# A change to a kernel

A Trainium2 kernel in raw Bass. Each change is traced through the code before it is run; then its result is given, and at the end why.

## The inputs

From the reference program:

~~~python
D_MODEL = 1024
BATCH = 1
SEQ = 4096
DEPTH = 1
DEC_BATCH = 8
DEC_SEQ = 16
PAST_LEN = 1024
CHUNK = 64
PLE_DIM = 256
H_A = 8
DK = 64
DV = 64
W_A = H_A * DV
QKV_A = 2 * H_A * DK + H_A * DV
CONV_W = 4
H_B = 8
D_B = 64
W_B = H_B * D_B
LEFT_CHUNKS = 8
BAND_PAST = LEFT_CHUNKS * CHUNK
MAX_REL = 128
N_REL = 2 * MAX_REL + 1
D_MIX = W_A + W_B
SPLIT_SIZES = (QKV_A, H_A, H_A, W_A, W_B, W_B, W_B, W_B)
D_PROJ = sum(SPLIT_SIZES)
EPS = 1e-6
kernel_name = 'hybrid_gdn_chunkband_streaming_step'
_drawn_inputs = setup_inputs
def setup_inputs(seed: int = 0) -> dict:
    key = jax.random.key(seed)
    ks = jax.random.split(key, 24)
    f32 = jnp.float32
    def nrm(k, shape, s):
        return jax.random.normal(k, shape, f32) * s
    wc = min(BAND_PAST, PAST_LEN)
    dt = jnp.exp(jax.random.uniform(ks[12], (DEPTH, H_A), f32, math.log(1e-3), math.log(1e-1)))
    return {
        'x_prompt': nrm(ks[0], (BATCH, SEQ, D_MODEL), 1.0),
        'x_sample': nrm(ks[1], (DEC_BATCH, DEC_SEQ, D_MODEL), 1.0),
        'state_conv': nrm(ks[2], (DEPTH, DEC_BATCH, CONV_W - 1, QKV_A), 1.0),
        'state_gdn': nrm(ks[3], (DEPTH, DEC_BATCH, H_A, DK, DV), 0.3),
        'cache_k': nrm(ks[4], (DEPTH, DEC_BATCH, wc, H_B, D_B), 1.0),
        'cache_v': nrm(ks[5], (DEPTH, DEC_BATCH, wc, H_B, D_B), 1.0),
        'p_prompt': nrm(ks[6], (DEPTH, BATCH, SEQ, PLE_DIM), 1.0),
        'p_sample': nrm(ks[7], (DEPTH, DEC_BATCH, DEC_SEQ, PLE_DIM), 1.0),
        'ln_g': 1.0 + nrm(ks[8], (DEPTH, D_MODEL), 0.05),
        'w_in': nrm(ks[9], (DEPTH, D_MODEL, D_PROJ), D_MODEL ** -0.5),
        'conv_w': nrm(ks[10], (DEPTH, CONV_W, QKV_A), CONV_W ** -0.5),
        'a_log': jnp.log(jax.random.uniform(ks[11], (DEPTH, H_A), f32, 1.0, 16.0)),
        'dt_bias': dt + jnp.log(-jnp.expm1(-dt)),
        'gdn_norm_g': 1.0 + nrm(ks[13], (DEPTH, DV), 0.05),
        'q_norm_g': 1.0 + nrm(ks[14], (DEPTH, D_B), 0.05),
        'k_norm_g': 1.0 + nrm(ks[15], (DEPTH, D_B), 0.05),
        'rel_bias': nrm(ks[16], (DEPTH, H_B, N_REL), 0.5),
        'w_out': nrm(ks[17], (DEPTH, D_MIX, D_MODEL), D_MIX ** -0.5),
        'w_ple_proj': nrm(ks[18], (DEPTH, PLE_DIM, D_MODEL), PLE_DIM ** -0.5),
        'ple_norm_g': 1.0 + nrm(ks[19], (DEPTH, D_MODEL), 0.05),
        'w_ple_gate': nrm(ks[20], (DEPTH, D_MODEL, D_MODEL), D_MODEL ** -0.5),
    }
def setup_inputs(seed=0):
    import zlib
    import numpy as np
    out = dict(_drawn_inputs(seed))
    spreads = {}
    factors = {'cache_k': 2.782,
     'gdn_norm_g': 3.034,
     'q_norm_g': 8.0,
     'rel_bias': 5.279,
     'ple_norm_g': 3.501}
    for name, (base, spread) in spreads.items():
        noise = np.random.default_rng([zlib.crc32(name.encode()), seed]).standard_normal(out[name].shape)
        drawn = base * np.exp(spread * noise) if base else spread * noise
        out[name] = jnp.asarray(drawn.astype(out[name].dtype))
    for name, factor in factors.items():
        out[name] = (out[name] * factor).astype(out[name].dtype)
    return out
~~~

## The kernel

This version passes the check below. Parts that the changes do not touch are left out, as marked.

~~~python
from contextlib import ExitStack
import concourse.bass as bass
import numpy as np
from concourse import mybir
F32 = mybir.dt.float32
F32R = mybir.dt.float32r
ACT = mybir.ActivationFunctionType
ALU = mybir.AluOpType
AX = mybir.AxisListType
P = 128
EPS = 1e-6
class Phase:
# ... lines 13 to 15 left out
    def sb(self, name, shape, dt=F32):
        return self.stack.enter_context(self.nc.sbuf_tensor(name, shape, dt))
    def ps(self, name, shape, dt=F32):
        return self.stack.enter_context(self.nc.psum_tensor(name, shape, dt))
    def sem(self, name):
        self.sems.append(self.nc.alloc_semaphore(name=name))
        return self.sems[-1]
# ... lines 23 to 25 left out
def waits_apart(eng, met, waits):
    regs = [(sem, value if isinstance(value, int) else eng.to_reg(value)) for sem, value in waits]
    eng.wait_ge(*met)
    for sem, value in regs:
        if not isinstance(value, int) or value > 0:
            eng.wait_ge(sem, value)
# ... lines 32 to 34 left out
def identity(eng, tile, filled):
    eng.memset(tile[:, :], 0.0).then_inc(filled, 1)
    eng.wait_ge(filled, 1)
    eng.affine_select(out=tile[:, :], in_=tile[:, :], compare_op=ALU.not_equal, fill=1.0, base=0,
                      pattern=[[-1, P]], channel_multiplier=1).then_inc(filled, 1)
def matmul3(nc, out, x_hi, x_lo, w_hi, w_lo, first, last):
    nc.tensor.matmul(out, x_hi, w_hi, start=first, stop=False)
    nc.tensor.matmul(out, x_hi, w_lo, start=False, stop=False)
    return nc.tensor.matmul(out, x_lo, w_hi, start=False, stop=last)
def load_weight(sp, k, stages, rows, there, lo_ok):
    if k >= len(stages):
        sp.wait_ge(lo_ok, k - len(stages) + 1)
    sp.dma_start(stages[k % len(stages)], rows).then_inc(there[k], 16)
def weight_hi(e, k, stages, hi, there, hi_ok):
    e.wait_ge(there[k], 16)
    e.activation(hi[k], stages[k % len(stages)], ACT.Copy).then_inc(hi_ok, 1)
def weight_lo(v, k, stages, hi, lo, hi_ok, lo_ok):
    v.wait_ge(hi_ok, k + 1)
    v.tensor_tensor(lo[k], stages[k % len(stages)], hi[k].bitcast(F32), ALU.subtract).then_inc(lo_ok, 1)
def project_a(nc, d, s):
    D, KT, QKV = s.D, s.D // P, s.QKV
    BLOCKS = s.SEQ // (2 * P)
    G = QKV // P
    HA, N, HALO, TAPS = s.HA, 2 * P, s.CONVW - 1, s.CONVW
    WCOLS = QKV + 2 * HA
    with ExitStack() as stack:
        ph = Phase(nc, stack)
        w_hi = ph.sb("a_w_hi", [P, KT, WCOLS], F32R)
# ... lines 63 to 69 stand in the diff
        act = [ph.sb(f"a_act{i}", [P, G, N]) for i in range(2)]
        taps = ph.sb("a_taps", [P, TAPS, G])
        lnT = ph.sb("a_lnT", [P, KT])
        ident = ph.sb("a_ident", [P, P])
        ssq = ph.sb("a_ssq", [P, 2])
        var = ph.sb("a_var", [P, 2])
        rstd = ph.sb("a_rstd", [P, 2])
        neg_half = ph.sb("a_neg_half", [P, 2])
        dt_b = ph.sb("a_dt", [2 * HA, 1])
        alog = ph.sb("a_alog", [2 * HA, 1])
# ... lines 80 to 88 stand in the diff
        consts = ph.sem("a_consts")
        filled = ph.sem("a_filled")
        cleared = ph.sem("a_cleared")
        rated = ph.sem("a_rated")
        w_in = [ph.sem(f"a_w_in{k}") for k in range(KT)]
        w_hi_ok = ph.sem("a_w_hi_ok")
        w_lo_ok = ph.sem("a_w_lo_ok")
        x_in = [ph.sem(f"a_x_in{i}") for i in range(2)]
        ssq_ok = ph.sem("a_ssq_ok")
        var_ok = ph.sem("a_var_ok")
        rstd_ok = ph.sem("a_rstd_ok")
        scaled = ph.sem("a_scaled")
        xT_ps = ph.sem("a_xT_ps")
        full_ok = ph.sem("a_full_ok")
        hi_ok = ph.sem("a_hi_ok")
        lo_ok = ph.sem("a_lo_ok")
# ... lines 105 to 109 left out
        ab_ok = ph.sem("a_ab_ok")
        ab_v = ph.sem("a_ab_v")
        ab_s = ph.sem("a_ab_s")
# ... lines 113 to 118 stand in the diff
        stages = [x[:, 0:WCOLS] for x in flat] + [x[:, WCOLS:2 * WCOLS] for x in flat[0:2]]
        block = stack.enter_context(nc.Block())
        @block.sync
        def _(sp):
            with nc.allow_non_contiguous_dma(reason="small per-channel constants, once"):
                sp.dma_start(lnT[:, :], d.ln_g.rearrange("(k p) -> p k", p=P)).then_inc(consts, 16)
                for j in range(TAPS):
                    sp.dma_start(taps[:, j, :], d.conv_w[j, :].rearrange("(g p) -> p g", p=P)).then_inc(consts, 16)
                sp.wait_ge(cleared, 2)
                sp.dma_start(dt_b[0:HA, :], d.dt_bias.rearrange("(h o) -> h o", o=1)).then_inc(consts, 16)
                sp.dma_start(alog[0:HA, :], d.a_log.rearrange("(h o) -> h o", o=1)).then_inc(consts, 16)
            for a in range(2):
                sp.dma_start(x_raw[a][:, :], d.x_p[a * P:(a + 1) * P, :]).then_inc(x_in[a], 16)
            for k in range(KT):
                load_weight(sp, k, stages, d.w_in[k * P:(k + 1) * P, 0:WCOLS], w_in, w_lo_ok)
            for a in range(2):
                sp.wait_ge(xT_ps, a + 1)
                sp.dma_start(x_raw[a][:, :], d.x_p[N + a * P:N + (a + 1) * P, :]).then_inc(x_in[a], 16)
            def load_ahead(b, src):
# ... lines 138 to 143 stand in the diff
                sp.dma_start(d.betaT[:, bass.ds(b * N, n)], beta[HA:2 * HA, 0:n]).then_inc(ab_stored, 16)
            def store(b, par):
                sp.wait_ge(silu, G * (b + 1))
                sp.dma_start(d.qkvT[:, bass.ds(b * N, N)].rearrange("(g p) t -> p g t", p=P),
                             act[par][:, :, :]).then_inc(stored[par], 16)
                store_ab(b, N)
            with sp.Fori(0, BLOCKS // 2 - 1) as i:
# ... lines 151 to 159 stand in the diff
            store(BLOCKS - 1, 1)
            sp.wait_ge(evac, 4 + G * (BLOCKS + 1))
            sp.dma_start(d.rawT_s.rearrange("(g p) t -> p g t", p=P), raw[0][:, :, HALO:HALO + P]).then_inc(last_rows, 16)
            store_ab(BLOCKS, P)
            for par in range(2):
# ... lines 165 to 170 stand in the diff
            pool.memset(neg_half[:, :], -0.5).then_inc(filled, 1)
            pool.wait_ge(filled, 3)
            def norm(t, a):
                waits_apart(pool, (filled, 3), [(ssq_ok, t + 1)])
                pool.tensor_scalar(var[:, a:a + 1], ssq[:, a:a + 1], 1.0 / D, EPS, ALU.mult, ALU.add).then_inc(var_ok, 1)
                pool.wait_ge(var_ok, t + 1)
                pool.tensor_tensor(rstd[:, a:a + 1], var[:, a:a + 1], neg_half[:, a:a + 1], ALU.pow).then_inc(rstd_ok, 1)
            for a in range(2):
                norm(a, a)
            with pool.Fori(0, BLOCKS) as b:
# ... lines 181 to 183 left out
        def _(e):
            e.sem_inc(evac, 4)
            e.wait_ge(consts, 16 * (TAPS + 3))
            e.activation(rate[:, :], alog[:, :], ACT.Exp).then_inc(rated, 1)
            def square(t, b, a, first=False):
                e.wait_ge(x_in[a], 16 * (b + 1))
                if not first:
                    e.wait_ge(ssq_ok, t)
                e.activation(squares[:, :], x_raw[a][:, :], ACT.Square, accum_out=ssq[:, a:a + 1]).then_inc(ssq_ok, 1)
            def scale(t, a):
                e.wait_ge(rstd_ok, t + 1)
# ... lines 195 to 201 stand in the diff
            scale(1, 1)
            for k in range(KT):
                weight_hi(e, k, stages, parts_hi, w_in, w_hi_ok)
                if k == 3:
                    split_hi(0, 0, 0)
                if k == 5:
                    split_hi(1, 0, 1)
            def run_block(b, par, tail=False):
                def conv_silu(g):
                    e.wait_ge(conv, TAPS * (G * b + g + 1))
                    e.activation(act[par][:, g, :], act[par][:, g, :], ACT.Silu).then_inc(silu, 1)
                for g in range(G):
# ... lines 214 to 217 left out
                    if not tail:
# ... lines 219 to 224 left out
                        if g == 4:
                            split_hi(2 * b + 2, 1 - par, 0)
                        if g == 5:
                            square(2 * b + 3, b + 1, 1)
                        if g == 6:
                            scale(2 * b + 3, 1)
                        if g == 9:
                            split_hi(2 * b + 3, 1 - par, 1)
                if not tail:
                    conv_silu(G - 1)
                    e.wait_ge(evac, 4 + G * (b + 1))
# ... lines 236 to 241 stand in the diff
            with e.Fori(0, BLOCKS // 2) as i:
                for par in range(2):
                    run_block(2 * i + par, par)
            run_block(BLOCKS, 0, tail=True)
        @block.tensor
        def _(pe):
            pe.wait_ge(filled, 2)
            def transposes(t, a):
                pe.wait_ge(scaled, t + 1)
                after_none(pe, full_ok, t)
                for k in range(KT):
                    last = nc.tensor.transpose(psT[:, k * P:(k + 1) * P], x_raw[a][:, k * P:(k + 1) * P], ident[:, :])
                last.then_inc(xT_ps, 1)
# ... lines 255 to 275 left out
            run_block(BLOCKS, 0, tail=True)
        @block.vector
        def _(v):
# ... lines 279 to 283 left out
            v.memset(gate[:, 0:N:P], 0.0).then_inc(cleared, 1)
            v.memset(gate_s[:, 0:N:s.DECT], 0.0).then_inc(cleared, 1)
            v.sem_inc(stored[0], 16)
# ... lines 287 to 310 stand in the diff
            v.memset(raw[0][:, :, 0:HALO], 0.0).then_inc(halo_ok, 1)
            def convolve(b, i, par, g):
                v.wait_ge(evac, 4 + G * b + g + 1)
# ... lines 314 to 318 left out
                v.tensor_scalar(out, raw[par][:, g, 0:N], taps[:, 0, g:g + 1], None, ALU.mult).then_inc(conv, 1)
# ... lines 320 to 323 left out
            def decays(b, gates, n):
                at = V_AB * b
# ... lines 326 to 341 left out
                v.tensor_scalar(g_[:, :], rx[:, :], rate[:, :], -1.0, ALU.mult, ALU.mult).then_inc(ab_v, 1)
                v.wait_ge(ab_v, at + 8)
                v.wait_ge(ab_stored, 32 * (b + 1))
                v.tensor_tensor_scan(gc[:, :], gates[:, :], g_[:, :], 0.0, ALU.mult, ALU.add).then_inc(ab_v, 1)
                v.tensor_scalar(bden[:, :], en[:, :], 1.0, None, ALU.add).then_inc(ab_v, 1)
                v.wait_ge(ab_v, at + 10)
                v.reciprocal(beta[:, :], bden[:, :]).then_inc(ab_v, 1)
            v.wait_ge(rated, 1)
            with v.Fori(0, BLOCKS // 2) as i:
                for par in range(2):
                    b = 2 * i + par
# ... lines 353 to 612 stand in the diff
    R = NS * HALO
    BANK = 512
    with ExitStack() as stack:
        ph = Phase(nc, stack)
        xs = ph.sb("c_xs", [P, G, NS, HALO + TS])
        fresh = ph.sb("c_fresh", [P, G, P])
        last = ph.sb("c_last", [P, G, HALO])
# ... lines 620 to 625 left out
        ident = ph.sb("c_ident", [P, P])
# ... lines 627 to 630 left out
        filled = ph.sem("c_filled")
# ... lines 632 to 637 left out
        stored = ph.sem("c_stored")
# ... lines 639 to 657 left out
        def _(pe):
# ... lines 659 to 664 left out
            for g in range(G):
                at = slice(g % 4 * P, (g % 4 + 1) * P)
# ... lines 667 to 723 left out
def delta(nc, d, s):
    NT = s.SEQ // P
    H, C = s.HA, s.DV
    PAIRS, GH = H // 2, H // 2
    W = H * C
# ... lines 729 to 738 left out
    with ExitStack() as stack:
        ph = Phase(nc, stack)
# ... lines 741 to 743 left out
        ident = ph.sb("d_ident", [P, P])
# ... lines 745 to 751 left out
        ssq = ph.sb("d_ssq", [P, 2 * H])
        var = ph.sb("d_var", [P, 2 * H])
# ... lines 754 to 764 left out
        KT = three("KT", [P, PAIRS, P])
# ... lines 766 to 773 left out
        T = ph.sb("d_T", [P, H, P])
# ... lines 775 to 789 left out
        consts = ph.sem("d_consts")
        filled = ph.sem("d_filled")
# ... lines 792 to 844 left out
        stored = [ph.sem(f"d_stored{i}") for i in range(3)]
# ... lines 846 to 862 left out
        def _(sp):
            sp.dma_start(masks[:, :, :], d.masks[:, 0:M_LEVEL + NL, :]).then_inc(consts, 16)
            sp.dma_start(gain[:, :], d.gdn_g.partition_broadcast(P)).then_inc(consts, 16)
            def load(a, t):
                at = bass.ds(t * P, P)
# ... lines 868 to 873 left out
            def store(a):
                sp.wait_ge(v_out, a.t + 4)
                sp.dma_start(d.mixed[bass.ds(a.t * P, P), 0:W], out[a.b][:, :]).then_inc(stored[a.b], 16)
# ... lines 877 to 955 left out
        def _(e):
            e.wait_ge(cleared, 4)
            def squares(a):
# ... lines 959 to 979 left out
            def take(a, kind, lv, g):
                n = SETS.index((kind, lv, g))
                e.wait_ge(t_l, NSETS * a.t + n + 1)
                dst = T if kind == "T" else P1
                e.activation(dst[:, g * GH:(g + 1) * GH, :], ps_l[n % 4][:, :].rearrange("p (h n) -> p h n", h=GH),
                             ACT.Copy).then_inc(l_s, 1)
# ... lines 986 to 1208 left out
            def take(a, kind, lv, g):
                n = SETS.index((kind, lv, g))
                x = TT[a.b][:, g * GH:(g + 1) * GH, :]
                v.wait_ge(t_l, NSETS * a.t + n + 1)
                v.tensor_tensor(x, x, ps_l[n % 4][:, :].rearrange("p (h n) -> p h n", h=GH), ALU.subtract).then_inc(l_v, 1)
# ... lines 1214 to 1294 left out
def delta_sample(nc, d, s):
    H, C = s.HA, s.DV
    PAIRS, GH = H // 2, H // 2
    W = H * C
    NS, TS = s.DECB, s.DECT
# ... lines 1300 to 1316 left out
        ph = Phase(nc, stack)
        masks = ph.sb("e_masks", [P, M_OWN + 1, P])
        ident = ph.sb("e_ident", [P, P])
# ... lines 1320 to 1327 left out
        ssq, var, rn = (ph.sb(f"e_{k}", [P, 2 * H]) for k in ("ssq", "var", "rn"))
# ... lines 1329 to 1332 left out
        KT, QT, KS, QS = (ph.sb(f"e_{k}", [P, PAIRS, P]) for k in ("KT", "QT", "KS", "QS"))
        right = ph.sb("e_right", [P, PAIRS, 4, P])
        dd, DT, base, TT, T, P1 = (ph.sb(f"e_{k}", [P, H, P]) for k in ("dd", "DT", "base", "TT", "T", "P1"))
# ... lines 1336 to 1341 left out
        ps = [ph.ps(f"e_ps{i}", [P, 512]) for i in range(8)]
# ... lines 1343 to 1349 left out
        stored = ph.sem("e_stored")
        LOADS = 6 + NS
# ... lines 1352 to 1422 left out
            def transposes(bank, src):
                for p in range(PAIRS):
                    last = nc.tensor.transpose(ps[bank][:, p * P:(p + 1) * P], src(p), ident[:, :])
                last.then_inc(t_ok, 1)
# ... lines 1427 to 1612 left out
    H, N = s.HB, s.NREL
    with ExitStack() as stack:
        ph = Phase(nc, stack)
        ext = ph.sb("r_ext", [H, s.EXT])
        loaded, filled, stored = ph.sem("r_loaded"), ph.sem("r_filled"), ph.sem("r_stored")
# ... lines 1618 to 1631 left out
    eng.affine_select(out=tile[:, :], in_=tile[:, :], compare_op=ALU.not_equal, fill=1.0, base=1 - P,
                      pattern=[[1, P]], channel_multiplier=1).then_inc(filled, 1)
def attend(nc, d, s):
    NT = s.SEQ // P
    H, C = s.HB, s.DB
    PAIRS, W = H // 2, H * C
    BACK = s.BAND // P
    KEYS = s.BAND + P
# ... lines 1640 to 1644 left out
        ph = Phase(nc, stack)
        KT = ph.sb("f_KT", [P, PAIRS, s.SEQ])
        V = ph.sb("f_V", [P, NT, W])
# ... lines 1648 to 1661 left out
        ident = ph.sb("f_ident", [P, P])
# ... lines 1663 to 1669 left out
        consts, filled = ph.sem("f_consts"), ph.sem("f_filled")
# ... lines 1671 to 1687 left out
        stored = [ph.sem(f"f_stored{i}") for i in range(2)]
# ... lines 1689 to 1719 left out
            def store(a):
                sp.wait_ge(out_ok, a.t + 1)
                sp.dma_start(d.mixed[slice(a.t * P, (a.t + 1) * P), W:2 * W], out[a.b][:, :]).then_inc(stored[a.b], 16)
# ... lines 1723 to 1954 left out
def attend_sample(nc, d, s):
    NS, TS = s.DECB, s.DECT
    H, C = s.HB, s.DB
    PAIRS, W = H // 2, H * C
    KT, KEYS = s.BAND // P, s.BAND + TS
# ... lines 1960 to 1964 left out
        ph = Phase(nc, stack)
        rows = ph.sb("g_rows", [P, 2 * W])
# ... lines 1967 to 1987 left out
        ident, anti = ph.sb("g_ident", [P, P]), ph.sb("g_anti", [P, P])
# ... lines 1989 to 1993 left out
        consts, filled, cleared = ph.sem("g_consts"), ph.sem("g_filled"), ph.sem("g_cleared")
# ... lines 1995 to 2004 left out
        stored = ph.sem("g_stored")
# ... lines 2006 to 2016 left out
        HALF = KEYS // 2
# ... lines 2018 to 2205 left out
def combine(nc, d, s):
    D, KT = s.D, s.D // P
# ... lines 2208 to 2210 left out
    TILES = s.SEQ // P + 1
    BANK = 512
    HALVES = D // BANK
    WEIGHTS = PT + MT + KT
    LOOP = (TILES - 5) // 2
    assert (TILES - 5) % 2 == 0 and MIX == D
    with ExitStack() as stack:
        ph = Phase(nc, stack)
        w_hi = ph.sb("h_w_hi", [P, WEIGHTS, D], F32R)
        w_lo = ph.sb("h_w_lo", [P, WEIGHTS, D], F32R)
# ... lines 2221 to 2234 left out
        squares = ph.sb("h_squares", [P, D], mybir.dt.bfloat16)
        ssq, var, rstd, exponent = (ph.sb(f"h_{k}", [P, 1]) for k in ("ssq", "var", "rstd", "exponent"))
        ident = ph.sb("h_ident", [P, P])
        psT = ph.ps("h_psT", [P, D])
# ... lines 2239 to 2241 left out
        consts = ph.sem("h_consts")
        filled = ph.sem("h_filled")
        w_in = [ph.sem(f"h_w_in{k}") for k in range(WEIGHTS)]
        w_hi_ok = ph.sem("h_w_hi_ok")
        w_lo_ok = ph.sem("h_w_lo_ok")
        m_in = [ph.sem(f"h_m_in{i}") for i in range(2)]
        x_in = ph.sem("h_x_in")
# ... lines 2249 to 2256 left out
        stored = [ph.sem(f"h_stored{i}") for i in range(2)]
        parts_hi, parts_lo = ([w[:, k, :] for k in range(WEIGHTS)] for w in (w_hi, w_lo))
        stages = [y[0][:, :], y[1][:, :], e[:, :], sig[:, :]]
        def weight(k):
            if k < MT:
                return d.w_out[k * P:(k + 1) * P, :]
            if k < PT + MT:
                return d.w_ple[(k - MT) * P:(k - MT + 1) * P, :]
            return d.w_gate[(k - PT - MT) * P:(k - PT - MT + 1) * P, :]
# ... lines 2266 to 2276 left out
        def rows(prompt, sample, a):
# ... lines 2278 to 2282 left out
        def _(sp):
# ... lines 2284 to 2286 left out
            def load_x(a):
                sp.dma_start(x[:, :], rows(d.x_p, d.x_s, a)).then_inc(x_in, 16)
# ... lines 2289 to 2468 left out
def build(nc, args, outs, s, masks):
# ... lines 2470 to 2472 left out
    d.x_p, d.x_s = x_prompt[0], x_sample.rearrange("b t c -> (b t) c")
    d.ln_g, d.w_in, d.conv_w, d.a_log, d.dt_bias = ln_g[0], w_in[0], conv_w[0], a_log[0], dt_bias[0]
# ... lines 2475 to 2484 left out
    def scratch(name, shape):
        return nc.dram_tensor(name, shape, F32, kind="Internal").ap()
    T = s.SEQ + P
    d.qkvT = scratch("qkvT", [s.QKV, T])
    d.gcT = scratch("gcT", [s.HA, T])
    d.betaT = scratch("betaT", [s.HA, T])
# ... lines 2491 to 2496 stand in the diff
    d.rows_b = scratch("rows_b", [T, 5 * s.HB * s.DB])
    project_a(nc, d, s)
    project_b(nc, d, s)
# ... lines 2500 to 2508 left out
    _, s.SEQ, s.D = inputs["x_prompt"].shape
    s.DECB, s.DECT, _ = inputs["x_sample"].shape
    _, s.CONVW, s.QKV = inputs["conv_w"].shape
    s.HA = inputs["a_log"].shape[1]
    _, s.HB, s.NREL = inputs["rel_bias"].shape
    _, _, s.BAND, _, s.DB = inputs["cache_k"].shape
# ... lines 2515 to 2536 left out
~~~

## The check

Each version is built for the chip and then run in the instruction-level simulator with its race detector on. The run must end, and the outputs must be finite and agree with the reference within bounds. A version can fail by a data race, a semaphore race, a deadlock, NaN or inf, wrong values, a read of memory that it has not written, or a refusal by the build. The simulator fills memory that was never written with NaN and refuses most reads of bytes that still belong to an earlier tile.

## Change 1, to the kernel above

~~~diff
--- before.py
+++ after.py
@@ -63,7 +63,7 @@
         w_lo = ph.sb("a_w_lo", [P, KT, WCOLS], F32R)
         x_raw = [ph.sb(f"a_x{i}", [P, D]) for i in range(2)]
         squares = ph.sb("a_squares", [P, D], mybir.dt.bfloat16)
-        x_full = ph.sb("a_x_full", [P, KT, P])
+        x_full = [ph.sb(f"a_x_full{i}", [P, KT, P]) for i in range(2)]
         xT_hi = [ph.sb(f"a_xT_hi{i}", [P, KT, N], F32R) for i in range(2)]
         xT_lo = [ph.sb(f"a_xT_lo{i}", [P, KT, N], F32R) for i in range(2)]
         raw = [ph.sb(f"a_raw{i}", [P, G, HALO + N]) for i in range(2)]
@@ -80,9 +80,9 @@
         rate = ph.sb("a_rate", [2 * HA, 1])
         gate = ph.sb("a_gate", [2 * HA, N])
         gate_s = ph.sb("a_gate_s", [2 * HA, N])
-        xa, na, u, en, w, ln_w, c, sp_, gc, beta = (ph.sb(f"a_{k}", [2 * HA, N]) for k in (
-            "xa", "na", "u", "en", "w", "ln_w", "c", "softplus", "gc", "beta"))
-        nx, rx, g_, bden = sp_, c, ln_w, w
+        xa, na, u, en, w, ln_w, c, sp_, gc = (ph.sb(f"a_{k}", [2 * HA, N]) for k in (
+            "xa", "na", "u", "en", "w", "ln_w", "c", "softplus", "gc"))
+        nx, rx, g_, bden, beta = sp_, c, ln_w, w, en
         psT = ph.ps("a_psT", [P, KT * P])
         psG = [ph.ps(f"a_psG{i}", [P, 512]) for i in range(4)]
         psAB = ph.ps("a_psAB", [P, 512])
@@ -113,6 +113,7 @@
         stored = [ph.sem(f"a_stored{i}") for i in range(2)]
         ab_stored = ph.sem("a_ab_stored")
         last_rows = ph.sem("a_last_rows")
+        spilled = [ph.sem(f"a_spilled{i}") for i in range(2)]
         V_AB, S_AB = 11, 3
         flat = [x[i][:, :, :].rearrange("p g n -> p (g n)") for x in (raw, act) for i in range(2)]
         parts_hi, parts_lo = ([w[:, k, :] for k in range(KT)] for w in (w_hi, w_lo))
@@ -138,6 +139,12 @@
                 for a in range(2):
                     sp.wait_ge(xT_ps, 2 * b + a + 3)
                     sp.dma_start(x_raw[a][:, :], src(a)).then_inc(x_in[a], 16)
+            def spill(b):
+                for a in range(2):
+                    sp.wait_ge(full_ok, 2 * b + a + 1)
+                    sp.dma_start(d.xT[bass.ds(2 * b + a, 1), :, :, :].rearrange("o p k t -> (o p) k t"),
+                                 x_full[a][:, :, :]).then_inc(spilled[a], 16)
+            spill(0)
             def store_ab(b, n):
                 sp.wait_ge(ab_v, V_AB * (b + 1))
                 sp.dma_start(d.gcT[:, bass.ds(b * N, n)], gc[0:HA, 0:n]).then_inc(ab_stored, 16)
@@ -151,9 +158,12 @@
                 for par in range(2):
                     b = 2 * i + par
                     load_ahead(b, lambda a: d.x_p[bass.ds((b + 2) * N + a * P, P), :])
+                    spill(b + 1)
                     store(b, par)
             load_ahead(BLOCKS - 2, lambda a: d.x_s)
+            spill(BLOCKS - 1)
             store(BLOCKS - 2, 0)
+            spill(BLOCKS)
             with nc.allow_non_contiguous_dma(reason="three columns, once"):
                 sp.wait_ge(evac, 4 + G * BLOCKS)
                 sp.dma_start(d.lastT.rearrange("(g p) t -> p g t", p=P), raw[1][:, :, N:]).then_inc(last_rows, 16)
@@ -165,6 +175,8 @@
                 sp.wait_ge(stored[par], 16 * (1 + BLOCKS // 2))
             sp.wait_ge(ab_stored, 32 * (BLOCKS + 2))
             sp.wait_ge(last_rows, 32)
+            for a in range(2):
+                sp.wait_ge(spilled[a], 16 * (BLOCKS + 1))
         @block.gpsimd
         def _(pool):
             identity(pool, ident, filled)
@@ -195,7 +207,7 @@
                 e.activation(x_raw[a][:, :], x_raw[a][:, :], ACT.Copy, scale=rstd[:, a:a + 1]).then_inc(scaled, 1)
             def split_hi(t, par, a):
                 e.wait_ge(full_ok, t + 1)
-                e.activation(xT_hi[par][:, :, a * P:(a + 1) * P], x_full[:, :, :], ACT.Copy).then_inc(hi_ok, 1)
+                e.activation(xT_hi[par][:, :, a * P:(a + 1) * P], x_full[a][:, :, :], ACT.Copy).then_inc(hi_ok, 1)
             square(0, 0, 0, first=True)
             square(1, 0, 1)
             scale(0, 0)
@@ -236,6 +248,7 @@
                     e.activation(raw[1 - par][:, :, 0:HALO], raw[par][:, :, N:], ACT.Copy).then_inc(halo_ok, 1)
                 e.wait_ge(ab_v, V_AB * b + 3)
                 e.activation(u[:, :], na[:, :], ACT.Exp).then_inc(ab_s, 1)
+                e.wait_ge(ab_stored, 32 * (b + 1))
                 e.activation(en[:, :], xa[:, :], ACT.Exp, scale=-1.0).then_inc(ab_s, 1)
                 e.wait_ge(ab_v, V_AB * b + 4)
                 e.activation(ln_w[:, :], w[:, :], ACT.Ln).then_inc(ab_s, 1)
@@ -287,24 +300,24 @@
             v.sem_inc(stored[1], 16)
             v.sem_inc(ab_stored, 32)
             v.wait_ge(consts, 16 * (TAPS + 3))
-            def full(t, first=False):
+            def full(t, a, b=None):
                 v.wait_ge(xT_ps, t + 1)
-                if not first:
-                    v.wait_ge(lo_ok, t)
-                v.tensor_tensor(x_full[:, :, :], psT[:, :].rearrange("p (k n) -> p k n", k=KT),
+                if b is not None:
+                    v.wait_ge(spilled[a], 16 * (b + 1))
+                v.tensor_tensor(x_full[a][:, :, :], psT[:, :].rearrange("p (k n) -> p k n", k=KT),
                                 lnT[:, :].unsqueeze(2).to_broadcast([P, KT, P]), ALU.mult).then_inc(full_ok, 1)
             def split_lo(t, par, a):
                 v.wait_ge(hi_ok, t + 1)
-                v.tensor_tensor(xT_lo[par][:, :, a * P:(a + 1) * P], x_full[:, :, :],
+                v.tensor_tensor(xT_lo[par][:, :, a * P:(a + 1) * P], x_full[a][:, :, :],
                                 xT_hi[par][:, :, a * P:(a + 1) * P].bitcast(F32), ALU.subtract).then_inc(lo_ok, 1)
             for k in range(KT):
                 weight_lo(v, k, stages, parts_hi, parts_lo, w_hi_ok, w_lo_ok)
                 if k == 2:
-                    full(0, first=True)
+                    full(0, 0)
                 if k == 3:
                     split_lo(0, 0, 0)
                 if k == 4:
-                    full(1)
+                    full(1, 1)
                 if k == 5:
                     split_lo(1, 0, 1)
             v.wait_ge(w_lo_ok, KT)
@@ -353,260 +366,228 @@
                     for g in range(G):
                         convolve(b, i, par, g)
                         if g == 3:
-                            full(2 * b + 2)
+                            full(2 * b + 2, 0, b)
                         if g == 4:
                             split_lo(2 * b + 2, 1 - par, 0)
                         if g == 8:
-                            full(2 * b + 3)
+                            full(2 * b + 3, 1, b)
                         if g == 9:
                             split_lo(2 * b + 3, 1 - par, 1)
                     decays(b, gate, N)
             decays(BLOCKS, gate_s, P)
 def project_b(nc, d, s):
     D, KT = s.D, s.D // P
-    TILES = s.SEQ // P
+    TILES = s.SEQ // P + 1
     W = s.HB * s.DB
-    SEG = 5
-    ZA, Q, K, V, ZB = range(SEG)
+    ZA, Q, K, V, ZB = range(5)
     FIRST = s.QKV + 2 * s.HA
     H, DB = s.HB, s.DB
+    LEAD, XBUFS, BANKS, STAGES = 3, 3, 8, 4
+    LOADS = (Q, K, V, ZA, ZB)
+    SLOT = {Q: 0, K: 1, V: 2, ZA: 0, ZB: 1}
+    visits = [(t, (Q, K)) for t in range(TILES)]
+    visits += [(t, (V,) if t < LEAD else (V, ZA)) for t in range(TILES)] + [(t, (ZA,)) for t in range(LEAD)]
+    visits += [(t, (ZB,)) for t in range(TILES)]
+    units = [(n, seg) for seg in (Q, K) for n in range(LEAD)]
+    units += [(n, seg) for n in range(LEAD, len(visits)) for seg in visits[n][1]]
+    ends = {n: u for u, (n, seg) in enumerate(units)}
+    heads_done = [u for u, (n, seg) in enumerate(units) if seg in (Q, K)]
+    plain_done = [u for u, (n, seg) in enumerate(units) if seg not in (Q, K)]
+    nth = {seg: [u for u, (n, x) in enumerate(units) if x == seg] for seg in LOADS}
+    used = {ZA: nth[Q][-1] + 1, ZB: nth[K][-1] + 1}
+    behind = {ZA: nth[Q][-1], ZB: nth[V][8]}
     with ExitStack() as stack:
         ph = Phase(nc, stack)
-        w_hi = ph.sb("b_w_hi", [P, KT, SEG * W], F32R)
-        w_lo = ph.sb("b_w_lo", [P, KT, SEG * W], F32R)
-        x_raw = [ph.sb(f"b_x{i}", [P, D]) for i in range(2)]
-        squares = ph.sb("b_squares", [P, D], mybir.dt.bfloat16)
-        x_full = ph.sb("b_x_full", [P, KT, P])
-        xT_hi = [ph.sb(f"b_xT_hi{i}", [P, KT, P], F32R) for i in range(2)]
-        xT_lo = [ph.sb(f"b_xT_lo{i}", [P, KT, P], F32R) for i in range(2)]
-        rows = ph.sb("b_rows", [P, SEG, W])
-        HALF = SEG * W // 2
-        spare = ph.sb("b_spare", [P, HALF])
-        head_sq = [spare[:, i * W:(i + 1) * W] for i in range(2)]
+        w_hi = [ph.sb(f"b_w_hi{i}", [P, KT, W], F32R) for i in range(3)]
+        w_lo = [ph.sb(f"b_w_lo{i}", [P, KT, W], F32R) for i in range(3)]
+        stage = [ph.sb(f"b_stage{i}", [P, W]) for i in range(STAGES)]
+        x_full = [ph.sb(f"b_x_full{i}", [P, KT, P]) for i in range(2)]
+        xT_hi = [ph.sb(f"b_xT_hi{i}", [P, KT, P], F32R) for i in range(XBUFS)]
+        xT_lo = [ph.sb(f"b_xT_lo{i}", [P, KT, P], F32R) for i in range(XBUFS)]
+        rows = [[ph.sb(f"b_rows{seg}_{i}", [P, W]) for i in range(2)] for seg in range(5)]
+        head_sq = [ph.sb(f"b_head_sq{i}", [P, W]) for i in range(2)]
         head_ms = [ph.sb(f"b_head_ms{i}", [P, H]) for i in range(2)]
         head_var = [ph.sb(f"b_head_var{i}", [P, H]) for i in range(2)]
         head_rstd = [ph.sb(f"b_head_rstd{i}", [P, H]) for i in range(2)]
         norm_g = ph.sb("b_norm_g", [P, 2, DB])
-        lnT = ph.sb("b_lnT", [P, KT])
-        ident = ph.sb("b_ident", [P, P])
-        ssq = ph.sb("b_ssq", [P, 2])
-        var = ph.sb("b_var", [P, 2])
-        rstd = ph.sb("b_rstd", [P, 2])
         neg_half = ph.sb("b_neg_half", [P, H])
-        psT = ph.ps("b_psT", [P, KT * P])
-        psP = [ph.ps(f"b_psP{i}", [P, W]) for i in range(SEG)]
+        psP = [ph.ps(f"b_psP{i}", [P, W]) for i in range(BANKS)]
         consts = ph.sem("b_consts")
         filled = ph.sem("b_filled")
-        w_in = [ph.sem(f"b_w_in{k}") for k in range(2 * KT)]
+        w_in = [ph.sem(f"b_w_in{i}") for i in range(STAGES)]
         w_hi_ok = ph.sem("b_w_hi_ok")
         w_lo_ok = ph.sem("b_w_lo_ok")
         x_in = [ph.sem(f"b_x_in{i}") for i in range(2)]
-        ssq_ok = ph.sem("b_ssq_ok")
-        var_ok = ph.sem("b_var_ok")
-        rstd_ok = ph.sem("b_rstd_ok")
-        scaled = ph.sem("b_scaled")
-        xT_ps = ph.sem("b_xT_ps")
-        full_ok = ph.sem("b_full_ok")
         hi_ok = ph.sem("b_hi_ok")
         lo_ok = ph.sem("b_lo_ok")
         prod = ph.sem("b_prod")
-        read = [ph.sem(f"b_read{i}") for i in range(SEG)]
+        taken = ph.sem("b_taken")
         sq_ok = ph.sem("b_sq_ok")
         ms_ok = ph.sem("b_ms_ok")
         head_var_ok = ph.sem("b_head_var_ok")
         head_rstd_ok = ph.sem("b_head_rstd_ok")
+        normed = ph.sem("b_normed")
         gained = ph.sem("b_gained")
-        stored = ph.sem("b_stored")
-        flat = rows[:, :, :].rearrange("p s n -> p (s n)")
-        stages = [flat[:, 0:HALF], flat[:, HALF:], spare[:, :]]
-        parts_hi, parts_lo = ([w[:, k, h * HALF:(h + 1) * HALF] for k in range(KT) for h in range(2)] for w in (w_hi, w_lo))
+        stored = [[ph.sem(f"b_stored{seg}_{i}") for i in range(2)] for seg in range(5)]
         block = stack.enter_context(nc.Block())
+        def buffer(u):
+            i = nth[units[u][1]].index(u)
+            return i % 2, i // 2
+        def out_free(eng, u):
+            k, before = buffer(u)
+            if before:
+                eng.wait_ge(stored[units[u][1]][k], 16 * before)
         @block.sync
         def _(sp):
-            with nc.allow_non_contiguous_dma(reason="small per-channel constants, once"):
-                sp.dma_start(lnT[:, :], d.ln_g.rearrange("(k p) -> p k", p=P)).then_inc(consts, 16)
+            def load_x(n):
+                if n >= 2:
+                    sp.wait_ge(lo_ok, n - 1)
+                sp.dma_start(x_full[n % 2][:, :, :], d.xT[visits[n][0]]).then_inc(x_in[n % 2], 16)
+            def load_w(seg):
+                at = FIRST + seg * W
+                for k in range(KT):
+                    m = KT * LOADS.index(seg) + k
+                    if m >= STAGES:
+                        sp.wait_ge(w_lo_ok, m - STAGES + 1)
+                    sp.dma_start(stage[m % STAGES][:, :], d.w_in[k * P:(k + 1) * P, at:at + W]).then_inc(w_in[m % STAGES], 16)
+            def store(u):
+                n, seg = units[u]
+                k, before = buffer(u)
+                if seg in (Q, K):
+                    sp.wait_ge(gained, heads_done.index(u) + 1)
+                else:
+                    sp.wait_ge(taken, plain_done.index(u) + 1)
+                t = visits[n][0]
+                sp.dma_start(d.rows_b[t * P:(t + 1) * P, seg * W:(seg + 1) * W], rows[seg][k][:, :]).then_inc(stored[seg][k], 16)
+            load_x(0)
+            load_w(Q)
             for n, g in enumerate((d.q_g, d.k_g)):
                 sp.dma_start(norm_g[:, n, :], g.partition_broadcast(P)).then_inc(consts, 16)
-            for a in range(2):
-                sp.dma_start(x_raw[a][:, :], d.x_p[a * P:(a + 1) * P, :]).then_inc(x_in[a], 16)
-            for k in range(2 * KT):
-                at = FIRST + k % 2 * HALF
-                load_weight(sp, k, stages, d.w_in[k // 2 * P:(k // 2 + 1) * P, at:at + HALF], w_in, w_lo_ok)
-            sp.wait_ge(xT_ps, 1)
-            sp.dma_start(x_raw[0][:, :], d.x_p[2 * P:3 * P, :]).then_inc(x_in[0], 16)
-            def tile_io(t, par, src):
-                if src is not None:
-                    sp.wait_ge(xT_ps, t + 2)
-                    sp.dma_start(x_raw[1 - par][:, :], src).then_inc(x_in[1 - par], 16)
-                waits_apart(sp, (consts, 16), [(read[seg], t + 2) for seg in (ZA, V, ZB)])
-                sp.wait_ge(gained, 2 * (t + 1))
-                sp.dma_start(d.rows_b[bass.ds(t * P, P), :], flat).then_inc(stored, 16)
-            with sp.Fori(0, TILES // 2 - 2) as i:
-                for par in range(2):
-                    t = 2 * i + par
-                    tile_io(t, par, d.x_p[bass.ds((t + 3) * P, P), :])
-            tile_io(TILES - 4, 0, d.x_p[(TILES - 1) * P:TILES * P, :])
-            tile_io(TILES - 3, 1, d.x_s)
-            tile_io(TILES - 2, 0, None)
-            tile_io(TILES - 1, 1, None)
-            tile_io(TILES, 0, None)
-            sp.wait_ge(stored, 16 * (TILES + 2))
+            load_x(1)
+            load_w(K)
+            load_x(2)
+            load_x(3)
+            load_x(4)
+            lag = 2
+            for u, (n, seg) in enumerate(units):
+                if u >= lag:
+                    store(u - lag)
+                if u == LEAD:
+                    load_w(V)
+                for x in (ZA, ZB):
+                    if u == behind[x] + 1:
+                        sp.wait_ge(prod, used[x])
+                        load_w(x)
+                if u == ends[n] and n + 5 < len(visits):
+                    load_x(n + 5)
+            for u in range(len(units) - lag, len(units)):
+                store(u)
+            for seg in range(5):
+                for k in range(2):
+                    sp.wait_ge(stored[seg][k], 16 * ((TILES + 1 - k) // 2))
         @block.gpsimd
         def _(pool):
-            identity(pool, ident, filled)
             pool.memset(neg_half[:, :], -0.5).then_inc(filled, 1)
-            pool.wait_ge(filled, 3)
-            def norm(t, a):
-                waits_apart(pool, (filled, 3), [(ssq_ok, t + 1)])
-                pool.tensor_scalar(var[:, a:a + 1], ssq[:, a:a + 1], 1.0 / D, EPS, ALU.mult, ALU.add).then_inc(var_ok, 1)
-                pool.wait_ge(var_ok, t + 1)
-                pool.tensor_tensor(rstd[:, a:a + 1], var[:, a:a + 1], neg_half[:, 0:1], ALU.pow).then_inc(rstd_ok, 1)
-            def head_norms(t):
-                for n in range(2):
-                    waits_apart(pool, (filled, 3), [(ms_ok, 2 * t + n + 1)])
-                    pool.tensor_scalar(head_var[n][:, :], head_ms[n][:, :], 1.0 / DB, EPS, ALU.mult, ALU.add)\
-                        .then_inc(head_var_ok, 1)
-                    pool.wait_ge(head_var_ok, 2 * t + n + 1)
-                    pool.tensor_tensor(head_rstd[n][:, :], head_var[n][:, :], neg_half[:, :], ALU.pow)\
-                        .then_inc(head_rstd_ok, 1)
-            norm(0, 0)
-            with pool.Fori(0, TILES // 2) as i:
-                for par in range(2):
-                    t = 2 * i + par
-                    norm(t + 1, 1 - par)
-                    head_norms(t)
-            head_norms(TILES)
+            pool.wait_ge(consts, 32)
+            pool.wait_ge(filled, 1)
+            def split_lo(n):
+                pool.wait_ge(hi_ok, n + 1)
+                pool.tensor_tensor(xT_lo[n % XBUFS][:, :, :], x_full[n % 2][:, :, :], xT_hi[n % XBUFS][:, :, :].bitcast(F32),
+                                   ALU.subtract).then_inc(lo_ok, 1)
+            for n in range(XBUFS):
+                split_lo(n)
+            for u, (n, seg) in enumerate(units):
+                if seg in (Q, K):
+                    i = heads_done.index(u)
+                    x = i % 2
+                    pool.wait_ge(ms_ok, i + 1)
+                    pool.tensor_scalar(head_var[x][:, :], head_ms[x][:, :], 1.0 / DB, EPS, ALU.mult, ALU.add).then_inc(head_var_ok, 1)
+                    pool.wait_ge(head_var_ok, i + 1)
+                    pool.tensor_tensor(head_rstd[x][:, :], head_var[x][:, :], neg_half[:, :], ALU.pow).then_inc(head_rstd_ok, 1)
+                    out = rows[seg][buffer(u)[0]][:, :].rearrange("p (h c) -> p h c", h=H)
+                    g = 0 if seg == Q else 1
+                    pool.wait_ge(normed, i + 1)
+                    pool.tensor_tensor(out, out, norm_g[:, g:g + 1, :].to_broadcast([P, H, DB]), ALU.mult).then_inc(gained, 1)
+                if u == ends[n] and n + XBUFS < len(visits):
+                    split_lo(n + XBUFS)
         @block.scalar
         def _(e):
-            def square(t, n, a, first=False):
-                e.wait_ge(x_in[a], 16 * n)
-                if not first:
-                    e.wait_ge(ssq_ok, t)
-                e.activation(squares[:, :], x_raw[a][:, :], ACT.Square, accum_out=ssq[:, a:a + 1]).then_inc(ssq_ok, 1)
-            def scale(t, a):
-                e.wait_ge(rstd_ok, t + 1)
-                e.activation(x_raw[a][:, :], x_raw[a][:, :], ACT.Copy, scale=rstd[:, a:a + 1]).then_inc(scaled, 1)
-            def split_hi(t, par):
-                e.wait_ge(full_ok, t + 1)
-                e.activation(xT_hi[par][:, :, :], x_full[:, :, :], ACT.Copy).then_inc(hi_ok, 1)
-            square(0, 1, 0, first=True)
-            scale(0, 0)
-            for k in range(KT):
-                for n in (2 * k, 2 * k + 1):
-                    weight_hi(e, n, stages, parts_hi, w_in, w_hi_ok)
-                if k == 0:
-                    split_hi(0, 0)
-            def run_tile(t, i, par, tail=False):
-                def take(seg, func):
-                    e.wait_ge(prod, SEG * t + seg + 1)
-                    e.activation(rows[:, seg, :], psP[seg][:, :], func).then_inc(read[seg], 1)
-                if not tail:
-                    square(t + 1, i + 1 + par, 1 - par)
-                    scale(t + 1, 1 - par)
-                e.wait_ge(stored, 16 * (t + 1))
-                take(ZA, ACT.Silu)
-                for n, seg in enumerate((Q, K)):
-                    e.wait_ge(prod, SEG * t + seg + 1)
-                    e.activation(head_sq[n], psP[seg][:, :], ACT.Square).then_inc(sq_ok, 1)
-                if not tail:
-                    split_hi(t + 1, 1 - par)
-                take(V, ACT.Copy)
-                take(ZB, ACT.Silu)
-            with e.Fori(0, TILES // 2) as i:
-                for par in range(2):
-                    run_tile(2 * i + par, i, par)
-            run_tile(TILES, TILES // 2, 0, tail=True)
+            def weight(seg):
+                for k in range(KT):
+                    m = KT * LOADS.index(seg) + k
+                    e.wait_ge(w_in[m % STAGES], 16 * (m // STAGES + 1))
+                    e.activation(w_hi[SLOT[seg]][:, k, :], stage[m % STAGES][:, :], ACT.Copy).then_inc(w_hi_ok, 1)
+            def split_hi(n):
+                e.wait_ge(x_in[n % 2], 16 * (n // 2 + 1))
+                e.activation(xT_hi[n % XBUFS][:, :, :], x_full[n % 2][:, :, :], ACT.Copy).then_inc(hi_ok, 1)
+            split_hi(0)
+            weight(Q)
+            split_hi(1)
+            weight(K)
+            split_hi(2)
+            for u, (n, seg) in enumerate(units):
+                if u == LEAD:
+                    weight(V)
+                for x in (ZA, ZB):
+                    if u == behind[x] + 2:
+                        weight(x)
+                e.wait_ge(prod, u + 1)
+                if seg in (Q, K):
+                    i = heads_done.index(u)
+                    if i >= 2:
+                        e.wait_ge(ms_ok, i - 1)
+                    e.activation(head_sq[i % 2][:, :], psP[u % BANKS][:, :], ACT.Square).then_inc(sq_ok, 1)
+                else:
+                    out_free(e, u)
+                    e.activation(rows[seg][buffer(u)[0]][:, :], psP[u % BANKS][:, :],
+                                 ACT.Copy if seg == V else ACT.Silu).then_inc(taken, 1)
+                if u == ends[n] and n + XBUFS < len(visits):
+                    split_hi(n + XBUFS)
         @block.tensor
         def _(pe):
-            pe.wait_ge(filled, 2)
-            def transposes(t, a, first=False):
-                pe.wait_ge(scaled, t + 1)
-                if not first:
-                    pe.wait_ge(full_ok, t)
+            for u, (n, seg) in enumerate(units):
+                pe.wait_ge(lo_ok, n + 1)
+                if u >= BANKS:
+                    v = u - BANKS
+                    if v in heads_done:
+                        pe.wait_ge(normed, heads_done.index(v) + 1)
+                    else:
+                        pe.wait_ge(taken, plain_done.index(v) + 1)
+                x_hi, x_lo = xT_hi[n % XBUFS], xT_lo[n % XBUFS]
+                hi, lo = w_hi[SLOT[seg]], w_lo[SLOT[seg]]
                 for k in range(KT):
-                    last = nc.tensor.transpose(psT[:, k * P:(k + 1) * P], x_raw[a][:, k * P:(k + 1) * P], ident[:, :])
-                last.then_inc(xT_ps, 1)
-            transposes(0, 0, first=True)
-            pe.wait_ge(lo_ok, 1)
-            for seg in range(SEG):
-                pe.wait_ge(read[seg], 1)
-            for k in range(KT):
-                pe.wait_ge(w_lo_ok, 2 * k + 2)
-                for seg in range(SEG):
-                    cols = slice(seg * W, (seg + 1) * W)
-                    last = matmul3(nc, psP[seg][:, :], xT_hi[0][:, k, :], xT_lo[0][:, k, :], w_hi[:, k, cols],
-                                   w_lo[:, k, cols], k == 0, k == KT - 1)
-                    if k == KT - 1:
-                        last.then_inc(prod, 1)
-                if k == 1:
-                    transposes(1, 1)
-            def run_tile(t, par, tail=False):
-                pe.wait_ge(lo_ok, t + 1)
-                for seg in range(SEG):
-                    pe.wait_ge(read[seg], t + 1)
-                    cols = slice(seg * W, (seg + 1) * W)
-                    for k in range(KT):
-                        last = matmul3(nc, psP[seg][:, :], xT_hi[par][:, k, :], xT_lo[par][:, k, :], w_hi[:, k, cols],
-                                       w_lo[:, k, cols], k == 0, k == KT - 1)
-                    last.then_inc(prod, 1)
-                    if seg == 1 and not tail:
-                        transposes(t + 1, 1 - par)
-            run_tile(1, 1)
-            with pe.Fori(0, TILES // 2 - 1) as i:
-                for par in range(2):
-                    run_tile(2 * i + (2 + par), par)
-            run_tile(TILES, 0, tail=True)
+                    if u == nth[seg][0]:
+                        pe.wait_ge(w_lo_ok, KT * LOADS.index(seg) + k + 1)
+                    last = matmul3(nc, psP[u % BANKS][:, :], x_hi[:, k, :], x_lo[:, k, :], hi[:, k, :], lo[:, k, :],
+                                   k == 0, k == KT - 1)
+                last.then_inc(prod, 1)
         @block.vector
         def _(v):
-            for seg in range(SEG):
-                v.sem_inc(read[seg], 1)
-            v.sem_inc(stored, 16)
-            v.wait_ge(consts, 48)
-            def full(t, first=False):
-                v.wait_ge(xT_ps, t + 1)
-                if not first:
-                    v.wait_ge(lo_ok, t)
-                v.tensor_tensor(x_full[:, :, :], psT[:, :].rearrange("p (k n) -> p k n", k=KT),
-                                lnT[:, :].unsqueeze(2).to_broadcast([P, KT, P]), ALU.mult).then_inc(full_ok, 1)
-            def split_lo(t, par):
-                v.wait_ge(hi_ok, t + 1)
-                v.tensor_tensor(xT_lo[par][:, :, :], x_full[:, :, :], xT_hi[par][:, :, :].bitcast(F32),
-                                ALU.subtract).then_inc(lo_ok, 1)
-            for k in range(KT):
-                if k == 0:
-                    full(0, first=True)
-                for n in (2 * k, 2 * k + 1):
-                    weight_lo(v, n, stages, parts_hi, parts_lo, w_hi_ok, w_lo_ok)
-                if k == 0:
-                    split_lo(0, 0)
-            def run_tile(t, par, tail=False):
-                def head_sums(n):
-                    v.wait_ge(sq_ok, 2 * t + n + 1)
-                    v.tensor_reduce(head_ms[n][:, :], head_sq[n].rearrange("p (h c) -> p h c", h=H), AX.X,
-                                    ALU.add).then_inc(ms_ok, 1)
-                def normalise(n, seg):
-                    out = rows[:, seg, :].rearrange("p (h c) -> p h c", h=H)
-                    v.wait_ge(head_rstd_ok, 2 * t + n + 1)
-                    if n == 0:
-                        v.wait_ge(stored, 16 * (t + 1))
-                    v.tensor_tensor(out, psP[seg][:, :].rearrange("p (h c) -> p h c", h=H),
-                                    head_rstd[n][:, :].unsqueeze(2).to_broadcast([P, H, DB]), ALU.mult)\
-                        .then_inc(read[seg], 1)
-                    v.wait_ge(read[seg], t + 2)
-                    v.tensor_tensor(out, out, norm_g[:, n:n + 1, :].to_broadcast([P, H, DB]), ALU.mult)\
-                        .then_inc(gained, 1)
-                head_sums(0)
-                if not tail:
-                    full(t + 1)
-                head_sums(1)
-                normalise(0, Q)
-                if not tail:
-                    split_lo(t + 1, 1 - par)
-                normalise(1, K)
-            with v.Fori(0, TILES // 2) as i:
-                for par in range(2):
-                    run_tile(2 * i + par, par)
-            run_tile(TILES, 0, tail=True)
+            def weight(seg):
+                for k in range(KT):
+                    m = KT * LOADS.index(seg) + k
+                    v.wait_ge(w_hi_ok, m + 1)
+                    v.tensor_tensor(w_lo[SLOT[seg]][:, k, :], stage[m % STAGES][:, :], w_hi[SLOT[seg]][:, k, :].bitcast(F32),
+                                    ALU.subtract).then_inc(w_lo_ok, 1)
+            weight(Q)
+            weight(K)
+            for i, u in enumerate(heads_done):
+                n, seg = units[u]
+                x = i % 2
+                if i == LEAD:
+                    weight(V)
+                out = rows[seg][buffer(u)[0]][:, :].rearrange("p (h c) -> p h c", h=H)
+                v.wait_ge(sq_ok, i + 1)
+                if i >= 2:
+                    v.wait_ge(head_var_ok, i - 1)
+                v.tensor_reduce(head_ms[x][:, :], head_sq[x][:, :].rearrange("p (h c) -> p h c", h=H), AX.X,
+                                ALU.add).then_inc(ms_ok, 1)
+                v.wait_ge(head_rstd_ok, i + 1)
+                out_free(v, u)
+                v.tensor_tensor(out, psP[u % BANKS][:, :].rearrange("p (h c) -> p h c", h=H),
+                                head_rstd[x][:, :].unsqueeze(2).to_broadcast([P, H, DB]), ALU.mult).then_inc(normed, 1)
+            weight(ZA)
+            weight(ZB)
 def sample_conv(nc, d, s):
     G, TAPS, HALO = s.QKV // P, s.CONVW, s.CONVW - 1
     NS, TS = s.DECB, s.DECT
@@ -2491,6 +2472,7 @@
     d.lastT = scratch("lastT", [s.QKV, s.CONVW - 1])
     d.rawT_s = scratch("rawT_s", [s.QKV, P])
     d.mixed = scratch("mixed", [T, 2 * s.HB * s.DB])
+    d.xT = scratch("xT", [T // P + 1, P, s.D // P, P])
     d.masks = masks
     s.EXT = 3 * P
     d.rel_ext = scratch("rel_ext", [s.HB, s.EXT])
~~~

### Trace

1. Hunks in order.
 - project_a: `x_full` becomes two tiles; `beta` becomes an alias of `en`; semaphores `spilled[0..1]` are added.
 - project_a sync: `spill(b)` writes `x_full[a]` to `d.xT[2b+a]`, with a final wait.
 - project_a scalar: `split_hi` reads `x_full[a]`, and there is a new `ab_stored` wait before `en`.
 - project_a vector: `full` drops `lo_ok, t` and gains `spilled[a] >= 16*(b+1)`.
 - project_b: rewritten with three weight slots, four stages, three xT buffers, eight banks and 165 unrolled units.
 - build: `d.xT` of `[T // P + 1, P, 8, P]` is added.

2. SBUF of project_a, bytes per partition, with KT=8, WCOLS=1552, G=12.
 - Weights 99328, x_raw 8192, squares 2048, x_full 8192, xT 32768, raw 24864, act 24576.
 - taps 192, lnT 32, ident 512, small columns 44, gates 2048, nine scratch tiles 9216.
 - The sum is 212012. The Trainium skill's SBUF page gives 224 less 16 KiB, which is about 208 KiB. Rounding each tile up to 32 bytes adds about 212, so about 600 remain. The alias of `beta` supplies the 1024 bytes needed. The space fits.

3. Does dropping `lo_ok, t` expose `x_full`? `full(2b+2, 0, b)` overwrites the tile read by `split_hi(2b)`, `split_lo(2b)` and `spill(b)`.
 - The spill is covered by `spilled[a] >= 16*(b+1)`: b=0 needs 16 from `spill(0)`, and b=15 needs 256 from spills 0..15.
 - `split_lo(2b)` waits on `hi_ok`, so the scalar read is older.
 - For the vector's own read, `convolve` at g<=3 waits `evac` of block b. That follows products which use `xT_lo` of tiles 2b and 2b+1. The PE wait lines for these are left out, but they are unchanged.
 - Full(1) writes the other tile for the first time. psT is still guarded by the transposes' `full_ok` wait.

4. Can spill deadlock? In iteration b, sync waits `xT_ps` 2b+4, then `full_ok` 2b+4, then `silu`.
 - Fulls 2b+2 and 2b+3 run inside vector block b and of the spills need only `spill(b)`, already issued.
 - Block 14: `load_ahead(14)` brings x_s for tiles 32 and 33, `spill(15)` and `store(14)` follow, then `spill(16)` waits `full_ok` 33 and 34 from vector block 15. That block needs stores 13 and 14 only.
 - There are 17 spills per parity, so the final wait of `16*(BLOCKS+1)` is met. The highest index is 33 and `d.xT` has 34 tiles, so it stays in bounds.

5. Is `beta` over `en` safe? `bden` reads `en`, `v.wait_ge(ab_v, at + 10)` follows, then the reciprocal writes.
 - The next overwrite is the scalar Exp, behind `ab_stored >= 32*(b+1)`, which counts the initial 32 plus stores 0..b-1.
 - Store b cannot add early, as it needs `ab_v` 11(b+1), which depends on that Exp.
 - In the tail the value is 544. `store(15)` precedes the `rawT_s` wait on sync and needs nothing from the scalar tail. No cycle arises.

6. project_b schedule, TILES=33.
 - Visits are 33 for Q,K, 33 for V or V,ZA, 3 for ZA and 33 for ZB: 102.
 - Units 0..5 are Q,Q,Q,K,K,K; Q/K end at 65; V is 66,67,68,69,71,...; ZA starts at 70 and ends at 131; ZB is 132..164.
 - `used` is ZA 65, ZB 66; `behind` is ZA 64, ZB 79. Each segment has 33 units.

7. Startup. `load_w(Q)` fills four stages, and m=4 waits `w_lo_ok` 1. Scalar needs only x_in[0] for `split_hi(0)`, then converts.
 - `load_x(1)` precedes `load_w(K)`, matching `split_hi(1)` before `weight(K)`.
 - `load_x(2)` waits `lo_ok` 1. Pool gets there after `consts` 32, whose two DMAs are already issued.
 - `load_x(4)` waits `lo_ok` 3, which follows `split_hi(2)` on x_in[0]=32 from `load_x(2)`.
 - Unit 2 needs `stored[Q][0] >= 16`, which is `store(0)` at iteration 2, reached without unit 2. At u=3 sync does `store(1)` and then the V loads; scalar and vector both convert V before their unit 3. This runs on.

8. Steady state. At `ends[n]` sync waits `lo_ok` n+4, which is pool's split n+3 after unit `ends[n]`.
 - Vector unit u needs `store(u-4)` at iteration u-2, which depends only on pool unit u-3. Units 5 and 68 need `store(u-2)` at iteration u, which depends on unit u-1.
 - The lag holds without a cycle.

9. Weight slot reuse.
 - Iteration 65: sync waits `prod` 65 (last Q is unit 64), then loads ZA m=24..31. m=28 needs `w_lo_ok` 25, from vector after its unit 65 and scalar at u=66. Neither waits for later sync work: unit 65's buffer was freed by `store(61)` at iteration 63, and `load_x(35)` was issued at iteration 61.
 - ZB: sync blocks in iteration 80 until scalar reaches u=81. Scalar unit 80 needs ZA's index 3, unit 76, stored at iteration 78. `load_x(44)` was issued at iteration 76. Vector is already waiting in `weight(ZB)`.
 - PE waits `w_lo_ok` per k at each first unit. Slots 0 and 1 are overwritten only after `prod` 65 and 66.

10. Buffers.
 - xT: `split_hi(n+3)` follows `prod` of `ends[n]`; for n=0 that is unit 3, after both Q and K of visit 0. Pool follows through `hi_ok`.
 - x_full: `load_x(n)` follows `lo_ok` n-1, which implies the scalar read.
 - Stages: reload m follows `w_lo_ok` m-3.
 - `head_sq` is guarded by `ms_ok` i-1, `head_ms` by `head_var_ok` i-1, `head_rstd` by pool's `normed` wait.
 - PSUM: bank u%8 is rewritten after `normed` or `taken` of u-8. The vector read follows `sq_ok`, so scalar and vector do not meet in one bank.

11. Semaphores. Each `x_in`, `w_in` and `stored` counter has one DMA in flight. Final counts are 17 and 16 stores, equal to `(TILES + 1 - k) // 2`.

12. Are the operands legal? Pool touches only SBUF: `x_full`, `xT_hi`, `xT_lo`, `rows`, `norm_g`, `neg_half`, `head_ms`, `head_var`, `head_rstd`. The page on PSUM forbids GpSimd there, and none is named. Its F32R output carries the same dtype the vector wrote. PSUM uses eight tiles of 512 fp32, exactly eight banks. project_b SBUF is roughly 164 KB.

13. Values. `d.xT[t]` is token tile t, 32 being the sample rows, with rstd and ln gain applied. Weight columns are `FIRST + seg*W`, output columns `seg*W`, as before. Sync waits for `spilled` before project_a ends; the phase boundary code is left out.

14. No fault was found. The riskiest new access is the scalar rewrite of `en` over `beta` awaiting store, closed by `e.wait_ge(ab_stored, 32 * (b + 1))`. Next is ZA overwriting Q's weights, closed by `sp.wait_ge(prod, used[x])`. The tight SBUF total fits by under 1 KiB. The forecast is a pass.

Verdict before the run: it passes the check (chance of passing: 84 in 100).

### Result

The version passed the check. It also gave the right result on a Trainium2 chip.

## Why change 1 passed

A near version deadlocked:

~~~text
DeadlockException: Deadlock detected!
simulate(): machine quiescent with 65 timeline(s) still parked — deadlock:
  core 0 I-2506: parked on SemWait { wait: SyncWait { sync_type: semaphore, id: 107, ant_name: Some("b_w_lo_ok"), wait_mode: sem_ge_imm, wait_value: Some(17), wait_reg: None }, receive_overhead_ns: 0 }
  core 0 I-3111: parked on SemWait { wait: SyncWait { sync_type: semaphore, id: 118, ant_name: Some("b_normed"), wait_mode: sem_ge_imm, wait_value: Some(3), wait_reg: None }, receive_overhead_ns: 35 }
[cut]
~~~

From that version to this one:

~~~diff
--- before.py
+++ after.py
@@ -395,5 +395,6 @@
     plain_done = [u for u, (n, seg) in enumerate(units) if seg not in (Q, K)]
     nth = {seg: [u for u, (n, x) in enumerate(units) if x == seg] for seg in LOADS}
-    behind = {ZA: nth[Q][-1], ZB: nth[K][-1]}
+    used = {ZA: nth[Q][-1] + 1, ZB: nth[K][-1] + 1}
+    behind = {ZA: nth[Q][-1], ZB: nth[V][8]}
     with ExitStack() as stack:
         ph = Phase(nc, stack)
@@ -467,16 +468,17 @@
             load_x(2)
             load_x(3)
-            load_w(V)
             load_x(4)
             lag = 2
             for u, (n, seg) in enumerate(units):
+                if u >= lag:
+                    store(u - lag)
+                if u == LEAD:
+                    load_w(V)
+                for x in (ZA, ZB):
+                    if u == behind[x] + 1:
+                        sp.wait_ge(prod, used[x])
+                        load_w(x)
                 if u == ends[n] and n + 5 < len(visits):
                     load_x(n + 5)
-                for x in (ZA, ZB):
-                    if u == behind[x] + 1:
-                        sp.wait_ge(prod, u)
-                        load_w(x)
-                if u >= lag:
-                    store(u - lag)
             for u in range(len(units) - lag, len(units)):
                 store(u)
~~~

The easiest place to break is the third Q unit. Vector's `out_free(v, u)` for unit 2 needs `stored` of buffer 0 at 16, so sync must issue `store(0)` before blocking on anything that vector does after unit 2. The V loads are such a thing. Load m=20 waits `w_lo_ok` at 20 - 4 + 1 = 17, and increment 17 comes from vector's `weight(V)`, which runs only at `i == LEAD`, after units 0 to 2.

The near version called `load_w(V)` before its loop, so before every `store`. Its message fits exactly. I-2506 is parked on `b_w_lo_ok` at 17, which is load m=20 on sync. I-3111 on `b_normed` at 3 is pool's `pool.wait_ge(normed, i + 1)` for i=2. Vector's own parked wait on `stored` lies in the cut part, so that link is likely, read from the code.

In this version `store(u - lag)` comes first in each iteration and `load_w(V)` waits for `u == LEAD`. `store(0)` and `store(1)` are then issued before m=20 blocks, and neither needs unit 2. The deciding rule comes from the code: sync is one in-order stream, and a wait there holds back every later store. The message confirms it.

The trace in hindsight. The forecast was right. Step 7 decided it: `store(0)` "at iteration 2, reached without unit 2", then V loads at u=3 behind `store(1)`.

Step 8 is incomplete: "Units 5 and 68 need `store(u-2)` at iteration u" omits unit 2 (handled in step 7), 69, 130, 131 and 134 to 164. Their stores are also issued at iteration u without needing unit u. Its general `store(u-4)` is also wrong for units 7, 71 and 129, which need `store(u-3)` at iteration u-1, and for units 6 and 8, which need the older stores 1 and 2. None of these needs unit u, so its conclusion stands. The other numbers recount correctly, including 212012 bytes, 102 visits and 165 units.

Steps 3 and 13 leaned on left-out PE waits and phase-boundary code; the pass agrees with both but does not display those lines. It settles that the tight space fits.

To carry over. When weight loads and output stores share one in-order issuing stream, take each blocking load, find the increment it waits for, and check that every store needed to reach that increment is issued earlier on that stream.
